# A change to a kernel

A Trainium2 kernel in raw Bass. Each change is traced through the code before it is run; then its result is given, and at the end why.

## The inputs

From the reference program:

~~~python
D_MODEL = 1024
BATCH = 1
SEQ = 256
DEPTH = 2
HEAD_DIM = 64
LRU_WIDTH = D_MODEL // 2
LRU_BLOCKS = LRU_WIDTH // HEAD_DIM
SB_HEADS = D_MODEL // 256
FOX_HEADS = D_MODEL // 256
SB_WIDTH = SB_HEADS * HEAD_DIM
FOX_WIDTH = FOX_HEADS * HEAD_DIM
D_MIX = LRU_WIDTH + SB_WIDTH + FOX_WIDTH
CONV_WIDTH = 4
LRU_C = 8.0
D_FF = 2816
Q_BLOCK = 128
N_SUB = 3
EPS = 1e-6
SPLIT_SIZES = (LRU_WIDTH, LRU_WIDTH,
               SB_WIDTH, SB_WIDTH, SB_WIDTH,
               FOX_WIDTH, FOX_WIDTH, FOX_WIDTH,
               FOX_HEADS)
N_IN = sum(SPLIT_SIZES)
SPLIT_POINTS = tuple(int(v) for v in np.cumsum(SPLIT_SIZES)[:-1])
CHUNK = 64
NEG_INF = -1e30
N_MIXERS = 4
GROUP_W = D_MODEL // N_MIXERS
D_MIX_2 = N_MIXERS * GROUP_W
POOL_WINDOWS = (2, 4, 8, 16)
N_POOL_GROUPS = len(POOL_WINDOWS)
POOL_GROUP = GROUP_W // N_POOL_GROUPS
CA_HEADS = GROUP_W // HEAD_DIM
CA_LEFT_CHUNKS = 8
CA_MAX_REL = 256
CA_REL_SIZE = CHUNK + CA_MAX_REL
SA_HEADS = GROUP_W // HEAD_DIM
def setup_inputs(seed=0):
    out = dict(first_inputs(seed))
    for name, value in second_inputs(seed + 1).items():
        if name != "x":
            out[name + "_2"] = value
    return out
def setup_inputs(seed=0):
    import zlib
    import numpy as np
    out = dict(_drawn_inputs(seed))
    spreads = {}
    factors = {'b_rgate': 8.0,
     'b_igate': 8.0,
     'g_mix_2': 3.311,
     'pool_scale_2': 4.66,
     'ca_rel_2': 2.877,
     'mla_g_cq_2': 8.0,
     'mla_g_ckv_2': 7.61,
     'g_group_2': 4.321,
     'g_ffn_2': 4.576}
    for name, (base, spread) in spreads.items():
        noise = np.random.default_rng([zlib.crc32(name.encode()), seed]).standard_normal(out[name].shape)
        drawn = base * np.exp(spread * noise) if base else spread * noise
        out[name] = jnp.asarray(drawn.astype(out[name].dtype))
    for name, factor in factors.items():
        out[name] = (out[name] * factor).astype(out[name].dtype)
    return out
~~~

## The kernel

This version passes the check below. Parts that the changes do not touch are left out, as marked.

~~~python
from contextlib import ExitStack
import numpy as np
import concourse.bass as bass
from concourse import mybir
F32 = mybir.dt.float32
F32R = mybir.dt.float32r
ALU = mybir.AluOpType
ACT = mybir.ActivationFunctionType
AX = mybir.AxisListType
D = 1024
S = 256
KD = 8
# ... lines 13 to 20 left out
TOPK = 64
GELU_C = 0.7978845608028654
LNEXP = "natural_log_exp_and_others"
def columns(spec):
    at, out = 0, {}
    for name, n in spec:
        out[name] = at
        at += n
    return out, at
CONST_SPEC = [("ident", 128), ("ones", 128), ("eps", 1), ("one", 1), ("bd", 128), ("ntri", 128), ("partner", 96), ("rev", 128), ("cos", 256), ("sin", 256),
              ("cnt", 512), ("causal", 128), ("nones", 128), ("chunk", 256), ("sbpos", 128), ("sb01", 128),
              ("onehot", 320)]
CONST, NCONST = columns(CONST_SPEC)
FIRST = CONST["bd"]
VEC_SPEC = [("c", 8), ("c2", 8), ("gfinal", 8), ("t5", 4)]
for _l in range(2):
    VEC_SPEC += [(f"bada{_l}", 72), (f"gnorm{_l}", 24), (f"convw{_l}", 16), (f"convb{_l}", 4), (f"br{_l}", 4),
                 (f"bi{_l}", 4), (f"lam{_l}", 4), (f"gmix{_l}", 8), (f"gqk{_l}", 2), (f"bf{_l}", 1),
                 (f"bmod{_l}", 48), (f"g2mix{_l}", 8), (f"gcq{_l}", 2), (f"gckv{_l}", 1),
                 (f"ggroup{_l}", 8), (f"gffn{_l}", 8), (f"wf{_l}", 32)]
VEC, NVEC = columns(VEC_SPEC)
SUBS = [("ffn", 0, 0), ("mix1", 0, 1), ("ffn", 0, 2), ("ffn", 1, 0), ("mix1", 1, 1), ("ffn", 1, 2),
        ("mix2", 0, 0), ("ffn", 0, 1), ("mix2", 1, 0), ("ffn", 1, 1)]
NSUB = len(SUBS)
NTICK = {"ffn": 33, "mix1": 14, "mix2": 14}
FIRST_ADA = 8
ADA_N = (21, 3, 20, 20, 3, 20, 3, 20, 2, 0)
NADA = 120
FFN_AT = {n: j for j, n in enumerate(n for n in range(NSUB) if SUBS[n][0] == "ffn")}
ATT0 = {1: 0, 4: 2, 6: 4, 8: 10}
# ... lines 51 to 60 stand in the diff
    if SUBS[n][0] == "ffn":
        at = [q for q in halves if q * NTICK["ffn"] // len(halves) == t]
    else:
        at = [q for q in halves if ADA_AT[SUBS[n][0]][q // 2] == t]
    return [(first + q // 2, q % 2) for q in at]
def build(nc, A):
    ctx = ExitStack()
    with ctx:
        def sb(name, shape, dtype=F32):
            return ctx.enter_context(nc.sbuf_tensor(name, shape, dtype))
        def sem(name):
            return ctx.enter_context(nc.semaphore(name))
        PS = ctx.enter_context(nc.psum_tensor("PS", [128, 8, 512], F32))
        ring = sb("ring", [128, NSLOT, SLOT])
        X = sb("X", [128, KD, S])
        HH = sb("HH", [128, KD, S], F32R)
        HL = sb("HL", [128, KD, S], F32R)
        WH = sb("WH", [128, NSPLIT, HALF], F32R)
        WL = sb("WL", [128, NSPLIT, HALF], F32R)
        WFH = sb("WFH", [128, 2, 32], F32R)
        WFL = sb("WFL", [128, 2, 32], F32R)
        SQ = sb("SQ", [128, KD, S])
        CN = sb("CN", [128, NCONST])
        VC = sb("VC", [128, NVEC])
        MOD = sb("MOD", [128, 240])
        AB = sb("AB", [128, 96])
        SM_ = sb("SMALL", [128, 160])
        R = sb("R", [128, S])
        CB = sb("CB", [128, 2, D])
        SCR_N = 22284
# ... lines 91 to 107 left out
        s_proj = sem("s_proj")
# ... lines 109 to 123 left out
        s_o, s_oss, s_od, s_ot, s_oh, s_ol = (sem("s_" + k) for k in ("o", "oss", "od", "ot", "oh", "ol"))
        s_op2, s_xp = sem("s_op2"), sem("s_xp")
# ... lines 126 to 140 left out
        for n, (kind, l, j) in enumerate(SUBS):
            UNIT0.append(len(units))
            if kind == "mix1":
                units += [(A[f"win{l}"][i], HALF) for i in range(8)] + [(A[f"winv{l}"][i], HALF) for i in range(2)]
                units += [(A[f"wout{l}"][i], HALF) for i in range(4)]
            elif kind == "mix2":
# ... lines 147 to 153 left out
        loads = [("ada", i) for i in range(FIRST_ADA)] + [("unit", 0)]
        for n in range(NSUB):
            for t in range(NTICK[SUBS[n][0]]):
                if UNIT0[n] + t + 1 < len(units):
                    loads.append(("unit", UNIT0[n] + t + 1))
                loads += [("ada", i) for i, j in ada_halves(n, t) if j == 0]
        place = {load: p for p, load in enumerate(loads)}
        def ada_source(i):
            return (f"ada{i // 36}", i % 36) if i < 72 else (f"mod{(i - 72) // 24}", (i - 72) % 24)
# ... lines 163 to 236 left out
        assert Scratch.at <= SCR_N - 512
        CAK = SQ[:, 0:4, :]
        OT = [SQ[:, 4 + i, :] for i in range(4)]
        OUT = SCR[:, 0:2048].rearrange("p (t d) -> p t d", t=2)
        stat = [SM_[:, 32 + 16 * i:48 + 16 * i] for i in range(4)]
        spl = SM_[:, 96:112]
        ca = SM_[:, 0:16]
        def ca_of(j):
            return SM_[:, j:j + 1]
        cb = SM_[:, 16:32]
        def softmax_of(t):
            return v3(P_SM[t], 4)
        def softmax2_of(a, t):
            n = 128 * (t + 1)
            return P2_SM[a % 2][:, 0:4 * n].rearrange("p (h k) -> p h k", h=4)
        def score_bank(n, b, t):
            w = 128 * (t + 1)
            return PS[:, b:b + t + 1, :].rearrange("p a s -> p (a s)").rearrange("p (h k) -> p h k", h=4)
        def depth_of(n):
            return NF if SUBS[n][0] == "ffn" else KD
        def down_half(n):
            return 2 * UNIT0[n + 1] - KD * depth_of(n) // 8
        def ends_in(n, u):
            kt = depth_of(n)
            return [c for c in range(KD) if (kt * c + kt - 1) // 16 == u]
        def summed(n, c):
            last = depth_of(n) * (c + 1) - 1
            if last % 8 == 7:
                return s_half, down_half(n) + last // 8 + 1
            return s_op, 6 * FFN_AT[n] + c + 1 - (c > 3)
# ... lines 267 to 276 stand in the diff
            return f"gmix{SUBS[n][1]}" if SUBS[n][0] == "mix1" else f"ggroup{SUBS[n][1]}"
        block = ctx.enter_context(nc.Block())
        @block.sync
        def _(e):
            e.dma_start(VC[:, :], A["vecs"]).then_inc(s_vec, 16)
            e.dma_start(CN[:, 0:FIRST], A["consts"][:, 0:FIRST]).then_inc(s_const, 16)
            e.dma_start(x_rows, A["x"].rearrange("(t p) d -> p t d", p=128)).then_inc(s_xload, 16)
            for p, (kind, i) in enumerate(loads):
                if p >= NSLOT:
                    was, j = loads[p - NSLOT]
                    if was == "ada":
                        e.wait_ge(s_mod, j + 1)
                    else:
                        e.wait_ge(s_lo, 2 * j + 2)
                if kind == "ada":
                    name, j = ada_source(i)
                    e.dma_start(ring[:, p % NSLOT, :], A[name][j]).then_inc(s_slot[p % NSLOT], 16)
                else:
                    source, n = units[i]
                    e.dma_start(ring[:, p % NSLOT, 0:2 * n], source).then_inc(s_slot[p % NSLOT], 16)
                if p == 14:
                    e.dma_start(CN[:, FIRST:], A["consts"][:, FIRST:]).then_inc(s_const_rest, 16)
            for t in range(2):
                for g in range(2):
                    e.wait_ge(s_proj, 40 + 2 * t + g + 1)
                    e.dma_start(A["out"][128 * t:128 * t + 128, 512 * g:512 * g + 512],
                                OUT[:, t, 512 * g:512 * g + 512]).then_inc(s_out, 16)
            e.wait_ge(s_out, 64)
        @block.gpsimd
        def _(e):
# ... lines 307 to 317 left out
            for n, (kind, l, _) in enumerate(SUBS):
                if kind == "mix1":
                    e.wait_ge(s_hl, 8 * n + 1)
                    e.dma_start(SW1[:, :], A[f"gates{l}"]).then_inc(s_gates, 16)
                if kind == "mix2":
# ... lines 323 to 346 left out
        def _(e):
# ... lines 348 to 374 left out
            def columns(n, u, b, freed, between=None):
                if freed:
                    e.wait_ge(s_proj, PROJ0[n] + freed)
                cols(2 * UNIT0[n] + 2 * u, n, PS[:, b, 0:256], u == 0)
                if between:
                    between()
                cols(2 * UNIT0[n] + 2 * u + 1, n, PS[:, b, 256:512], False)
            def tokens(n, u, b, freed, between):
                e.wait_ge(s_proj, PROJ0[n] + freed)
                for i in range(2):
                    h = 2 * UNIT0[n] + 2 * u + i
                    wh, wl = (v3(w, 4) for w in half_of(h))
                    e.wait_ge(s_hi, h + 1)
                    for t in range(2):
                        out, q = PS[:, b, 256 * t:256 * t + 256], slice(128 * t, 128 * t + 128)
                        for k in range(4):
                            mm(out, HH[:, 4 * i + k, q], wh[:, k, :], start=i == 0 and t == 0 and k == 0, stop=False, skip=True)
                            mm(out, HL[:, 4 * i + k, q], wh[:, k, :], start=False, stop=False, skip=True)
                    e.wait_ge(s_lo, h + 1)
                    for t in range(2):
                        out, q = PS[:, b, 256 * t:256 * t + 256], slice(128 * t, 128 * t + 128)
                        for k in range(4):
                            last = mm(out, HH[:, 4 * i + k, q], wl[:, k, :], start=False, stop=i == 1 and k == 3, skip=True)
                    last.then_inc(s_half, 1)
                    if i == 0:
                        between()
            def turned_out(n, o):
                e.wait_ge(s_od, o + 1)
                if o > OUT0[n]:
                    e.wait_ge(s_ol, o)
                for c in range(2):
# ... lines 406 to 412 stand in the diff
                    if r == 0 and c >= 2:
                        e.wait_ge(s_xp, m8 + c - 1)
                    if r == 1 and c in (2, 3):
                        e.wait_ge(s_xp, m8 + c + 5)
                    if r == 1 and c >= 4:
                        e.wait_ge(s_x, 8 * n + c - 3)
                    for j, k in enumerate(ks):
                        i = len(ks) * c + j
                        h = hr + i // 8
                        wh, wl = (v3(w, KD) for w in half_of(h))
                        if i % 8 == 0:
                            e.wait_ge(s_hi, h + 1)
                        if c == 0 and SUBS[n][0] == "mix1" and k < 4:
                            e.wait_ge(s_gnl, 4 * SUBS[n][1] + k + 1)
                        elif c == 0:
                            e.wait_ge(s_ol, tile_ready(n, k))
                        mm(out, wh[:, i % 8, :], YH[:, k, :], start=j == 0, stop=False)
                        mm(out, wh[:, i % 8, :], YL[:, k, :], start=False, stop=False)
                        if i % 8 == 0:
                            e.wait_ge(s_lo, h + 1)
                        last = mm(out, wl[:, i % 8, :], YH[:, k, :], start=False, stop=j == len(ks) - 1)
                        if i % 8 == 7:
                            last.then_inc(s_half, 1)
                        elif j == len(ks) - 1:
                            last.then_inc(s_op2, 1)
                    for step in between.get(c, ()):
                        step()
            def out_proj(n, xh, xl, ready):
                kt = depth_of(n)
                h0 = down_half(n)
# ... lines 443 to 474 left out
            def mixer1(n):
                l = SUBS[n][1]
                a0, r0, p0, o0 = ATT0[n], TR0[n], PROJ0[n], OUT0[n]
# ... lines 478 to 494 left out
                def head_sums():
                    e.wait_ge(s_fxsq, l + 1)
                    e.wait_ge(s_fabs, l + 1)
                    for k in range(4):
                        last = mm(PS[:, 6 + k // 2, 256 * (k % 2):256 * (k % 2) + 256], bd, v3(FSQ, 4)[:, k, :])
                    last.then_inc(s_fxss, 1)
# ... lines 501 to 510 left out
                def fox_turn(t):
                    e.wait_ge(s_aex, a0 + t + 1)
                    for kt in range(t + 1):
                        r = t + kt
                        if r == 1:
                            e.wait_ge(s_gnr, l + 1)
                        if r == 2:
                            e.wait_ge(s_apt, r0 + 1)
                        for h in range(4):
                            last = e.transpose(PS[:, 6 + r % 2, 128 * h:128 * h + 128], softmax_of(t)[:, h, 128 * kt:128 * kt + 128], ident)
                        last.then_inc(s_atr, 1)
                def fox_values():
                    e.wait_ge(s_apt, r0 + 3)
                    e.wait_ge(s_proj, p0 + 9)
# ... lines 525 to 530 left out
                def stick_scores(p):
                    e.wait_ge(s_aex, a0 + p + 1)
                    for h in (2 * p, 2 * p + 1):
                        z = PS[:, 2 + h, 0:384]
                        mm(z[:, 0:256], SBK[:, h, 0:128], SBQ[:, p, :], start=True, stop=False, skip=True)
                        last = mm(z[:, 256:384], SBK[:, h, 128:256], SBQ[:, p, 128:256], start=False, stop=False, skip=True)
                    last.then_inc(s_z, 1)
                def stick_sums(p):
                    e.wait_ge(s_zs, 2 * l + p + 1)
                    for h in (2 * p, 2 * p + 1):
                        c, s_ = PS[:, 2 + h, 0:384], SBS[p][:, h % 2, :]
                        mm(c, ntri, s_, start=False, stop=False, skip=True)
                        mm(c[:, 128:256], nones, s_[:, 256:384], start=False, stop=False, skip=True)
                        last = mm(v3(c, 3)[:, 0:3:2, :], ident,
                                  const("sbpos").rearrange("p (o k) -> p o k", o=1).to_broadcast([128, 2, 128]),
                                  start=False, stop=True, skip=True)
                    last.then_inc(s_cum, 1)
                def stick_values(t):
                    e.wait_ge(s_ze, 2 * l + 2)
                    e.wait_ge(s_proj, p0 + 10)
                    for h in range(4):
                        for kt in range(t + 1):
                            q = 128 * (t + kt)
                            last = mm(PS[:, 2 + t, 64 * h:64 * h + 64], SBL[h // 2][:, h % 2, q:q + 128], SBV[:, kt, 64 * h:64 * h + 64],
                                      start=kt == 0, stop=kt == t)
                    last.then_inc(s_spv, 1)
                def recurrence_sums():
                    e.wait_ge(s_gnsq, l + 1)
                    for k in range(4):
                        last = mm(PS[:, 7, 0:256], ones, GT[:, k, :], start=k == 0, stop=k == 3)
                    last.then_inc(s_gnss, 1)
                def beside_sbv():
                    fox_turn(1)
                    stick_scores(1)
                    stick_sums(0)
                columns(n, 0, 0, 0)
                columns(n, 1, 1, 0)
                columns(n, 2, 0, 1, lambda: (gate(0), gate(1)))
                columns(n, 3, 1, 2, lambda: (gate(2), gate(3)))
# ... lines 570 to 576 stand in the diff
                e.wait_ge(s_fsel, 32)
# ... lines 578 to 597 stand in the diff
                    sum_square(n + 1, c)
            def bias_of_distance():
                mm(PS[0:4, 0, 0:320], VC[0:32, VEC["t5"]:VEC["t5"] + 4], const("onehot", None, 32)).then_inc(s_t5mm, 1)
            def mixer2(n):
                l = SUBS[n][1]
                h0 = 2 * UNIT0[n]
                a0, r0, p0, o0 = ATT0[n], TR0[n], PROJ0[n], OUT0[n]
                def latent(u, b, freed):
                    e.wait_ge(s_proj, p0 + freed)
                    out = PS[:, b, 0:256]
                    for i in range(2):
                        h = h0 + 2 * u + i
                        wh, wl = (v3(w, 4) for w in half_of(h))
                        e.wait_ge(s_hi, h + 1)
                        for k in range(4):
                            mm(out, wh[:, k, :], HH[:, 4 * i + k, :], start=i == 0 and k == 0, stop=False)
                            mm(out, wh[:, k, :], HL[:, 4 * i + k, :], start=False, stop=False)
                        e.wait_ge(s_lo, h + 1)
                        for k in range(4):
                            last = mm(out, wl[:, k, :], HH[:, 4 * i + k, :], start=False, stop=i == 1 and k == 3)
                        last.then_inc(s_half, 1)
                def index_scores(t, g):
                    m = 128 * (t + 1)
                    per = 512 // m
                    u = 6 * l + (g if t == 0 else 2 + g)
                    if u >= 6 * l + 2:
                        e.wait_ge(s_relu, u - 1)
                    for j in range(per):
                        h = g * per + j
                        last = mm(PS[:, 4 + u % 2, m * j:m * j + m], IQ[:, h // 2, 128 * t:128 * t + 128], IK[:, h % 2, 0:m])
# ... lines 628 to 708 left out
                def attend(a, t, r, o, of):
                    e.wait_ge(s_apt, r)
                    if o > o0:
                        e.wait_ge(s_o, o)
# ... lines 713 to 717 left out
                def pooled(t, o):
                    e.wait_ge(s_poolw, 32 * (l + 1))
                    e.wait_ge(s_pmix, l + 1)
                    e.wait_ge(s_o, o)
# ... lines 722 to 730 left out
                columns(n, 0, 0, 0)
                columns(n, 1, 1, 0)
                columns(n, 2, 0, 1)
                columns(n, 3, 1, 2)
                e.wait_ge(s_proj, p0 + 3)
# ... lines 736 to 742 left out
                e.wait_ge(s_proj, p0 + 4)
# ... lines 744 to 748 left out
                columns(n, 5, 1, 4, beside_saq)
                latent_sums()
                columns(n, 6, 0, 5, lambda: (keys(), values_of_latent()))
# ... lines 752 to 764 left out
                def beside_cak():
                    pooled(1, o0 + 3)
                    turn(a0 + 2, 0, r0 + 3)
                    turned_out(n, o0 + 1)
                    attend(a0 + 2, 0, r0 + 4, o0 + 4, of_sa)
                    turned_out(n, o0 + 2)
                    sa_score(a0 + 3, 1)
                columns(n, 7, 1, 6, beside_caq)
                attend(a0, 0, r0 + 1, o0, of_mla)
                tokens(n, 8, 0, 7, beside_cav)
                attend(a0 + 1, 1, r0 + 3, o0 + 2, of_mla)
                turned_out(n, o0)
                columns(n, 9, 1, 8, beside_cak)
                turned_out(n, o0 + 3)
                turn(a0 + 3, 1, r0 + 4)
                turned_out(n, o0 + 4)
                e.wait_ge(s_toe_ca, 64 * (l + 1))
                e.wait_ge(s_proj, p0 + 10)
# ... lines 783 to 787 left out
                turned_out(n, o0 + 5)
                out_round(n, 0, {
                    1: (lambda: turned_out(n, o0 + 6),),
                    2: (lambda: turn(a0 + 5, 1, r0 + 7),),
                    4: (lambda: attend(a0 + 5, 1, r0 + 9, o0 + 7, of_ca),),
                    6: (lambda: turned_out(n, o0 + 7),),
# ... lines 794 to 812 left out
            for n, (kind, l, _) in enumerate(SUBS):
                if n == 1:
                    e.wait_ge(s_const_rest, 16)
                if kind == "mix1":
                    mixer1(n)
                elif kind == "mix2":
# ... lines 819 to 832 left out
        def _(e):
# ... lines 834 to 840 left out
            def hi(u):
                if u >= len(units):
                    return
                w = units[u][1]
                e.wait_ge(*landed(("unit", u)))
                for i in (2 * u, 2 * u + 1):
                    if i >= NSPLIT:
                        e.wait_ge(s_half, i - NSPLIT + 1)
                    e.activation(half_of(i)[0], slot_of(("unit", u))[:, w * (i % 2):w * (i % 2) + w], ACT.Copy).then_inc(s_hi, 1)
# ... lines 850 to 861 left out
            def down(n):
                for u in range(NTICK[SUBS[n][0]])[-depth_of(n) // 2:]:
                    hi(UNIT0[n] + u + 1)
                    for c in ends_in(n, u - (NTICK[SUBS[n][0]] - depth_of(n) // 2)):
                        e.wait_ge(s_x, 8 * n + c + 1)
                        square(n + 1, c)
            def ffn(n):
                j = FFN_AT[n]
                for f in range(NF):
                    hi(UNIT0[n] + f + 1)
# ... lines 872 to 883 left out
            def tile_scale(n, o):
                ss, rs = SM_[:, 112 + o % 2:113 + o % 2], SM_[:, 114 + o % 2:115 + o % 2]
                e.wait_ge(s_o, o + 1)
# ... lines 887 to 889 left out
            def tile_out(n, o):
                at, t = OTILES[SUBS[n][0]][o - OUT0[n]]
# ... lines 892 to 896 left out
            def mixer1(n):
                l = SUBS[n][1]
                u0, h0 = UNIT0[n], 2 * UNIT0[n]
                a0, r0, p0, o0 = ATT0[n], TR0[n], PROJ0[n], OUT0[n]
                def projected(u, out, b, scale=1.0):
                    e.wait_ge(s_half, h0 + 2 * u + 2)
                    e.activation(out, pair(b), ACT.Copy, scale=scale).then_inc(s_proj, 1)
# ... lines 904 to 910 left out
                def stick_logs(p):
                    z, l_ = PS[:, 2 + 2 * p:4 + 2 * p, 0:384], SBL[p]
                    e.wait_ge(s_z, 2 * l + p + 1)
                    step(e.activation(l_, z, ACT.Abs))
                    step(e.activation(l_, l_, ACT.Exp, scale=-1.0))
                    e.activation(l_, l_, ACT.Ln, bias=one, scale=1.0).then_inc(s_zl, 1)
# ... lines 917 to 930 left out
                hi(u0 + 1)
                e.wait_ge(s_zero1, 4)
                projected(0, LX[:, 0:2, 3:259], 0)
                hi(u0 + 2)
                projected(1, LX[:, 2:4, 3:259], 1)
                hi(u0 + 3)
                gate_out(0)
                gate_out(1)
                projected(2, LG[:, 0:2, :], 0)
                hi(u0 + 4)
                gate_out(2)
                gate_out(3)
                projected(3, LG[:, 2:4, :], 1)
                e.wait_ge(s_proj, p0 + 4)
                e.activation(GT, LG, ACT.Square).then_inc(s_gelusq, 1)
                hi(u0 + 5)
                e.wait_ge(s_sig, 4 * l + 4)
                e.wait_ge(s_prep, 1)
                for i in range(4):
                    c = 8 * l + i
                    e.activation(TT[:, i, :], G[:, i, 0, :], ACT.Tanh, scale=spl[:, c:c + 1])
                e.wait_ge(s_gelup, l + 1)
                e.activation(GT, GT, ACT.Sigmoid, scale=2.0 * GELU_C).then_inc(s_lrut, 1)
                projected(4, FXR[:, 0:2, :], 0)
                hi(u0 + 6)
                lnexp()
                for i in range(4):
                    c = 8 * l + i
                    last = e.activation(AA[:, i, :], G[:, i, 0, :], ACT.Exp, scale=spl[:, c + 4:c + 5])
                last.then_inc(s_lrue, 1)
                e.wait_ge(s_fabs, l + 1)
                step(e.activation(F1, F1, ACT.Exp, scale=-1.0))
                e.activation(F1, F1, ACT.Ln, bias=one[0:4, :], scale=1.0).then_inc(s_fln, 1)
# ... lines 964 to 973 stand in the diff
                step(e.activation(sq, ms, ACT.Ln, bias=eps, scale=1.0 / 64))
                e.activation(sq, sq, ACT.Exp, scale=-0.5).then_inc(s_fxr, 1)
                projected(6, SBQ, 0, 0.125)
                hi(u0 + 8)
                e.wait_ge(s_ylru, l + 1)
                e.activation(GT, LG, ACT.Square).then_inc(s_gnsq, 1)
                e.wait_ge(s_half, h0 + 16)
                spread(SBK, 1).then_inc(s_proj, 1)
# ... lines 982 to 994 stand in the diff
                for k in range(4):
                    e.wait_ge(s_gny, 4 * l + k + 1)
                    e.activation(YH[:, k, :], LG[:, k, :], ACT.Copy).then_inc(s_gnh, 1)
                stick_weights(0)
# ... lines 999 to 1012 stand in the diff
                for c in range(KD):
                    e.wait_ge(s_x, 8 * n + c + 1)
                    square(n + 1, c)
            def mixer2(n):
                l = SUBS[n][1]
                u0, h0 = UNIT0[n], 2 * UNIT0[n]
                a0, r0, p0, o0 = ATT0[n], TR0[n], PROJ0[n], OUT0[n]
                def landed_in(u):
                    e.wait_ge(s_half, h0 + 2 * u + 2)
                def projected(u, out, b, scale=1.0):
                    landed_in(u)
                    e.activation(out, pair(b), ACT.Copy, scale=scale).then_inc(s_proj, 1)
                def by_head(dst, b):
                    src = pair(b)
                    e.activation(dst[0:64, 0:4:2, :], src[0:64, :, :], ACT.Copy)
                    return e.activation(dst[0:64, 1:4:2, :], src[64:128, :, :], ACT.Copy)
                def positive(t, g):
                    m = 128 * (t + 1)
                    per = 512 // m
                    u = 6 * l + (g if t == 0 else 2 + g)
                    e.wait_ge(s_tk, u + 1)
                    rl = RL[t][:, 0:8 * m].rearrange("p (h k) -> p h k", h=8)
                    e.activation(rl[:, g * per:(g + 1) * per, :], v3(PS[:, 4 + u % 2, :], per), ACT.Relu).then_inc(s_relu, 1)
                def exponents2(a, t, scale, turns):
                    p3, s3, st = softmax2_of(a, t), score_bank(n, 2, t), stat[a % 2]
                    at = 4 if a < a0 + 2 else 0
                    e.wait_ge(s_amx, a + 1)
                    e.wait_ge(s_atr, turns)
                    for h in range(4):
# ... lines 1042 to 1049 left out
                hi(u0 + 1)
                projected(0, IQ[:, 0:2, :], 0)
                hi(u0 + 2)
                projected(1, IQ[:, 2:4, :], 1)
                hi(u0 + 3)
# ... lines 1055 to 1060 left out
                e.activation(SAK[64:128, 1, :], PS[0:64, 0, 0:256], ACT.Copy).then_inc(s_proj, 1)
                hi(u0 + 4)
# ... lines 1063 to 1066 left out
                e.activation(MSQ[:, 0:2, :], pair(1), ACT.Square).then_inc(s_proj, 1)
# ... lines 1068 to 1072 left out
                hi(u0 + 5)
                landed_in(4)
                e.activation(MSQ[:, 2, :], PS[:, 0, 0:256], ACT.Square).then_inc(s_msq, 1)
                e.activation(CKV, PS[:, 0, 0:256], ACT.Copy).then_inc(s_proj, 1)
# ... lines 1077 to 1080 left out
                hi(u0 + 6)
# ... lines 1082 to 1089 left out
                hi(u0 + 7)
# ... lines 1091 to 1095 left out
                hi(u0 + 8)
# ... lines 1097 to 1100 left out
                hi(u0 + 9)
# ... lines 1102 to 1107 left out
                hi(u0 + 10)
# ... lines 1109 to 1120 left out
                e.activation(CAK[64:128, 1:4:2, :], src[64:128, :, :], ACT.Copy).then_inc(s_proj, 1)
                hi(u0 + 11)
# ... lines 1123 to 1132 left out
                hi(u0 + 12)
# ... lines 1134 to 1137 left out
                hi(u0 + 13)
                tile_out(n, o0 + 7)
                hi(u0 + 14)
# ... lines 1141 to 1154 left out
            hi(0)
            for n, (kind, l, _) in enumerate(SUBS):
# ... lines 1157 to 1164 left out
                if kind == "mix1":
                    mixer1(n)
                elif kind == "mix2":
# ... lines 1168 to 1171 left out
            for t in range(2):
                for g in range(2):
                    e.wait_ge(s_xt, 8 + 2 * t + g + 1)
                    e.activation(OUT[:, t, 512 * g:512 * g + 512], PS[:, 2 * t + g, :], ACT.Copy).then_inc(s_proj, 1)
        @block.vector
        def _(e):
# ... lines 1178 to 1189 left out
            def lo(u):
                if u >= len(units):
                    return
                w = units[u][1]
                taken.append(("unit", u))
                for i in (2 * u, 2 * u + 1):
                    wh, wl = half_of(i)
                    e.wait_ge(s_hi, i + 1)
                    tt(wl, slot_of(("unit", u))[:, w * (i % 2):w * (i % 2) + w], wh.bitcast(F32), ALU.subtract).then_inc(s_lo, 1)
            def ada_half(i, j):
                if j == 0:
                    taken.append(("ada", i))
                    e.wait_ge(*landed(("ada", i)))
                bias = vec(f"bada{i // 36}", 2 * (i % 36) + j) if i < 72 else vec(f"bmod{(i - 72) // 24}", 2 * ((i - 72) % 24) + j)
                w = slot_of(("ada", i))[:, D * j:D * j + D]
# ... lines 1205 to 1208 left out
            def ada(n, t):
                for i, j in ada_halves(n, t):
                    ada_half(i, j)
# ... lines 1212 to 1226 left out
            def gates(n):
                gcol = MOD[:, 24 * n + 16:24 * n + 24]
                e.wait_ge(s_mod, 12 * n + 12)
                if n < 6 and SUBS[n][0] == "ffn":
                    step(ts(gcol, gcol, 1.0, 0.5, ALU.add, ALU.mult))
                elif n < 6:
                    step(ts(gcol, gcol, 1.0, None, ALU.add, None))
# ... lines 1234 to 1238 left out
            def down(n):
                kind = SUBS[n][0]
                gates(n)
                first = NTICK[kind] - depth_of(n) // 2
                for t in range(first, NTICK[kind]):
                    lo(UNIT0[n] + t + 1)
                    for c in ends_in(n, t - first):
                        residual(n, c)
                    ada(n, t)
            def ffn(n):
                j = FFN_AT[n]
                for f in range(NF):
                    lo(UNIT0[n] + f + 1)
# ... lines 1252 to 1255 left out
                    ada(n, f)
# ... lines 1257 to 1290 left out
            def tile_rest(n, o):
                at, t = OTILES[SUBS[n][0]][o - OUT0[n]]
# ... lines 1293 to 1298 left out
            def partial(n, c):
                e.wait_ge(*summed2(n, 0, c))
                stt(X[:, c, :], out_bank2(0, c), MOD[:, 24 * n + 16 + c:24 * n + 17 + c], X[:, c, :], ALU.mult,
                    ALU.add).then_inc(s_xp, 1)
            def mixer1(n):
                l = SUBS[n][1]
                u0 = UNIT0[n]
                a0, r0, p0, o0 = ATT0[n], TR0[n], PROJ0[n], OUT0[n]
                cw, cbv = VEC[f"convw{l}"], VEC[f"convb{l}"]
                F0, F1 = FT[0:4, 0, :], FT[0:4, 1, :]
                def conv(i):
                    e.wait_ge(s_proj, p0 + i // 2 + 1)
# ... lines 1311 to 1327 left out
                def fox_tile(t):
# ... lines 1329 to 1332 left out
                    tt(v3(OT[t], 4), v3(PS[:, 6 + t, 0:256], 4),
                       st[:, 12:16].rearrange("p (h o) -> p h o", o=1).to_broadcast([128, 4, 64]), ALU.mult).then_inc(s_o, 1)
                def stick_tile(t):
                    e.wait_ge(s_spv, 2 * l + t + 1)
                    e.tensor_copy(OT[2 + t], PS[:, 2 + t, 0:256]).then_inc(s_o, 1)
                def stick_softplus(p):
                    s_ = SBS[p]
                    e.wait_ge(s_zl, 2 * l + p + 1)
                    step(stt(s_, PS[:, 2 + 2 * p:4 + 2 * p, 0:384], 0.0, SBL[p], ALU.max, ALU.add))
                    for h in range(2):
                        diag = v3(s_[:, h, :], 3)[:, 0:3:2, :]
                        last = tt(diag, diag, const("sb01").rearrange("p (o k) -> p o k", o=1).to_broadcast([128, 2, 128]), ALU.mult)
                    last.then_inc(s_zs, 1)
                lo(u0 + 1)
                ada(n, 0)
                lo(u0 + 2)
                conv(0)
                conv(1)
                lo(u0 + 3)
                conv(2)
                conv(3)
                lo(u0 + 4)
                ada(n, 3)
                e.wait_ge(s_gelusq, l + 1)
                step(ts(GT, GT, 0.044715, 1.0, ALU.mult, ALU.add))
                tt(GT, GT, LG, ALU.mult).then_inc(s_gelup, 1)
                lo(u0 + 5)
                e.wait_ge(s_sig, 4 * l + 4)
                tt(U, U, G[:, :, 1, :], ALU.mult)
                e.wait_ge(s_wf, l + 1)
                step(ts(F0, PS[0:4, 6, 0:256], VC[0:4, VEC[f"bf{l}"]:VEC[f"bf{l}"] + 1], None, ALU.add, None))
                stt(F1, F0, -1.0, F0, ALU.mult, ALU.max).then_inc(s_fabs, 1)
# ... lines 1365 to 1371 stand in the diff
                stt(TT, q, 1.0, TT, ALU.add, ALU.mult).then_inc(s_om, 1)
                e.wait_ge(s_fln, l + 1)
                step(stt(F0, F0, 0.0, F1, ALU.min, ALU.subtract))
                step(e.tensor_tensor_scan(F1, F0, F0, 0.0, ALU.add, ALU.bypass))
                e.wait_ge(s_zero1, 4)
                every = F1.rearrange("p (o s) -> p o s", o=1).to_broadcast([4, 4, 256])
                ts(FK[64:68, :, :], every, -1.0, None, ALU.mult, None)
                ts(FQ[96:100, :, :], every, 1.0, None, ALU.mult, None).then_inc(s_F, 1)
                e.wait_ge(s_mult, l + 1)
                step(tt(TT, TT, U, ALU.mult))
                for i in range(3):
                    e.tensor_tensor_scan(U[:, i, :], AA[:, i, :], TT[:, i, :], 0.0, ALU.mult, ALU.add)
                step(e.tensor_tensor_scan(U[:, 3, :], AA[:, 3, :], TT[:, 3, :], 0.0, ALU.mult, ALU.add))
                lo(u0 + 7)
                tt(LG, U, GT, ALU.mult).then_inc(s_ylru, 1)
                head_norms()
                lo(u0 + 8)
                maxima(0)
                maxima(1)
                lo(u0 + 9)
                e.wait_ge(s_gnr, l + 1)
# ... lines 1393 to 1398 stand in the diff
                    e.wait_ge(s_gnh, 4 * l + k + 1)
                    tt(YL[:, k, :], LG[:, k, :], YH[:, k, :].bitcast(F32), ALU.subtract).then_inc(s_gnl, 1)
                fox_tile(0)
                fox_tile(1)
                lo(u0 + 11)
                diagonal(n, o0)
# ... lines 1405 to 1425 stand in the diff
                    e.wait_ge(*summed2(n, 1, c))
                    stt(X[:, c, :], out_bank2(1, c), MOD[:, 24 * n + 16 + c:24 * n + 17 + c], X[:, c, :], ALU.mult,
                        ALU.add).then_inc(s_x, 1)
            def mixer2(n):
                l = SUBS[n][1]
                u0 = UNIT0[n]
                a0, r0, p0, o0 = ATT0[n], TR0[n], PROJ0[n], OUT0[n]
                rq = SM_[:, 118:120]
                def index_sum(t):
                    m = 128 * (t + 1)
                    rl = RL[t][:, 0:8 * m].rearrange("p (h k) -> p h k", h=8)
                    sc = SC[t][:, 0:m]
                    e.wait_ge(s_sav, l + 1)
                    for h in range(8):
                        e.wait_ge(s_relu, 6 * l + (h // 4 + 1 if t == 0 else 3 + h // 2))
                        ins = stt(sc, rl[:, h, :], IW[:, t, h:h + 1], chunk_of[t] if h == 0 else sc, ALU.mult, ALU.add)
                        if h < 7:
                            step(ins)
                    ins.then_inc(s_wsum, 1)
                def largest(t, rounds):
                    m = 128 * (t + 1)
                    m8 = stat[2 + t][:, 0:8]
                    for r in rounds:
                        src = SC[t][:, 0:m] if r == 0 else WK[t][:, 0:m]
                        if r == 0:
                            e.wait_ge(s_wsum, 2 * l + t + 1)
                        step(e.max(m8, src))
                        step(e.match_replace(WK[t][:, 0:m], m8, src, LOWEST))
                def selected(t):
# ... lines 1455 to 1458 left out
                def key_turn():
                    cos, sin = const("cos"), const("sin")
                    k1, k2 = ROT[64:96, 0:256], ROT[64:96, 256:512]
                    e.wait_ge(s_proj, p0 + 3)
# ... lines 1463 to 1492 left out
                def attended2(a, o):
# ... lines 1494 to 1498 left out
                    tt(v3(OT[o % 4], 4), v3(PS[:, 6, 0:256], 4),
                       st[:, 12:16].rearrange("p (h o) -> p h o", o=1).to_broadcast([128, 4, 64]), ALU.mult).then_inc(s_o, 1)
                def pooled(t, o):
                    e.wait_ge(s_poolmm, 2 * l + t + 1)
                    tile_free(o)
                    tt(OT[o % 4], PS[:, 6, 0:256], PSR, ALU.mult).then_inc(s_o, 1)
                def pool_sums(part):
                    cnt = v3(const("cnt"), 2)
                    if part == 0:
                        e.wait_ge(s_zero2, 9)
                        e.wait_ge(s_proj, p0 + 7)
# ... lines 1510 to 1523 left out
                lo(u0 + 1)
                ada(n, 0)
                lo(u0 + 2)
                ada(n, 1)
                lo(u0 + 3)
                ada(n, 2)
                lo(u0 + 4)
# ... lines 1531 to 1533 left out
                lo(u0 + 5)
# ... lines 1535 to 1537 left out
                lo(u0 + 6)
                latent_norm()
                largest(0, (3, 4, 5))
                lo(u0 + 7)
# ... lines 1542 to 1544 left out
                lo(u0 + 8)
# ... lines 1546 to 1551 left out
                lo(u0 + 9)
# ... lines 1553 to 1563 left out
                lo(u0 + 10)
# ... lines 1565 to 1571 left out
                lo(u0 + 11)
# ... lines 1573 to 1580 left out
                gates(n)
                partial(n, 0)
                lo(u0 + 12)
                partial(n, 1)
                tile_rest(n, o0 + 6)
                partial(n, 2)
                partial(n, 3)
                attended2(a0 + 5, o0 + 7)
                partial(n, 4)
                diagonal(n, o0 + 7)
                partial(n, 5)
                lo(u0 + 13)
                partial(n, 6)
                tile_rest(n, o0 + 7)
                partial(n, 7)
                lo(u0 + 14)
                e.wait_ge(s_xp, 8 * MIX_AT[n] + 8)
# ... lines 1598 to 1613 left out
            lo(0)
            for n, (kind, l, _) in enumerate(SUBS):
# ... lines 1616 to 1618 left out
                if kind == "mix1":
                    mixer1(n)
                elif kind == "mix2":
# ... lines 1622 to 1671 left out
def lay_out(a):
# ... lines 1673 to 1691 left out
    for l in range(2):
# ... lines 1693 to 1709 left out
        out[f"ada{l}"] = turned(a["w_ada"][l])
# ... lines 1711 to 1722 left out
        out[f"wout{l}"] = np.concatenate([blocks(wo[list(ks)].reshape(-1, 1024)) for ks in ROUNDS["mix1"]])
# ... lines 1724 to 1728 left out
        out[f"gates{l}"] = np.ascontiguousarray(g.transpose(2, 0, 1, 3)).reshape(128, 1024)
# ... lines 1730 to 1755 left out
        out[f"wout2_{l}"] = np.concatenate([blocks(w[list(ks)].reshape(-1, 1024)) for ks in ROUNDS["mix2"]])
# ... lines 1757 to 1782 left out
~~~

## The check

Each version is built for the chip and then run in the instruction-level simulator with its race detector on. The run must end, and the outputs must be finite and agree with the reference within bounds. A version can fail by a data race, a semaphore race, a deadlock, NaN or inf, wrong values, a read of memory that it has not written, or a refusal by the build. The simulator fills memory that was never written with NaN and refuses most reads of bytes that still belong to an earlier tile.

## Change 1, to the kernel above

~~~diff
--- before.py
+++ after.py
@@ -51,10 +51,10 @@
 TR0 = {1: 0, 4: 3, 6: 6, 8: 15}
 MIX_AT = {1: 0, 4: 1, 6: 2, 8: 3}
 PROJ0 = {1: 0, 4: 10, 6: 20, 8: 30}
-ROUNDS = {"mix1": ((0, 1, 2, 3, 6, 7), (4, 5)), "mix2": ((6, 7, 0, 1, 4, 5), (2, 3))}
+ROUNDS = {"mix1": ((0, 1, 2, 3), (6, 7, 4, 5)), "mix2": ((6, 7, 0, 1, 4, 5), (2, 3))}
 OTILES = {"mix1": ((6, 0), (6, 1), (4, 0), (4, 1)), "mix2": ((6, 0), (0, 0), (6, 1), (0, 1), (4, 0), (4, 1), (2, 0), (2, 1))}
 OUT0 = {1: 0, 4: 4, 6: 8, 8: 16}
-ADA_AT = {"mix1": (0, 3, 5), "mix2": (0, 1, 2)}
+ADA_AT = {"mix1": (0, 3, 8), "mix2": (0, 1, 2)}
 def ada_halves(n, t):
     first = FIRST_ADA + sum(ADA_N[:n])
     halves = range(2 * ADA_N[n])
@@ -267,10 +267,13 @@
         def tile_ready(n, k):
             return OUT0[n] + max(i for i, (at, _) in enumerate(OTILES[SUBS[n][0]]) if at == k - k % 2) + 1
         def summed2(n, r, c):
-            last = (6 * c + 5, 49 + 2 * c)[r]
+            k, k0 = (len(ROUNDS[SUBS[n][0]][i]) for i in (r, 0))
+            last = (k0 * KD if r else 0) + k * c + k - 1
             if last % 8 == 7:
                 return s_half, down_half(n) + last // 8 + 1
-            return s_op2, 12 * MIX_AT[n] + 6 * r + c + 1 - (c > 3)
+            if SUBS[n][0] == "mix1":
+                return s_op2, 8 * SUBS[n][1] + 4 * r + c // 2 + 1
+            return s_op2, 16 + 12 * SUBS[n][1] + 6 * r + c + 1 - (c > 3)
         def out_bank2(r, c):
             return PS[:, ((0, 1), (2, 3, 0, 1))[r][c % (2, 4)[r]], 0:256]
         def gains_of(n):
@@ -406,7 +409,7 @@
                     last = mm(PS[:, 7, 256 + 128 * c:384 + 128 * c], OT[o % 4][:, 128 * c:128 * c + 128], DG[o % 2])
                 last.then_inc(s_ot, 1)
             def out_round(n, r, between):
-                ks, hr = ROUNDS[SUBS[n][0]][r], down_half(n) + 6 * r
+                ks, hr = ROUNDS[SUBS[n][0]][r], down_half(n) + r * len(ROUNDS[SUBS[n][0]][0])
                 m8 = 8 * MIX_AT[n]
                 for c in range(KD):
                     out = out_bank2(r, c)
@@ -570,7 +573,8 @@
                 forget()
                 columns(n, 4, 0, 3)
                 columns(n, 5, 1, 4)
-                columns(n, 6, 0, 5, head_sums)
+                columns(n, 6, 0, 5)
+                head_sums()
                 columns(n, 7, 1, 6)
                 e.wait_ge(s_fox, l + 1)
                 e.wait_ge(s_F, l + 1)
@@ -578,20 +582,21 @@
                 e.wait_ge(s_sig, 4 * l + 4)
                 fox_score(0)
                 fox_score(1)
-                e.wait_ge(s_proj, p0 + 7)
-                tokens(n, 8, 0, 7, lambda: (recurrence_sums(), fox_turn(0)))
-                e.wait_ge(s_proj, p0 + 8)
-                stick_scores(0)
+                def beside_fxv():
+                    e.wait_ge(s_proj, p0 + 8)
+                    stick_scores(0)
+                    recurrence_sums()
+                    fox_turn(0)
+                tokens(n, 8, 0, 7, beside_fxv)
                 tokens(n, 9, 1, 8, beside_sbv)
                 fox_values()
                 stick_sums(1)
-                turned_out(n, o0)
-                turned_out(n, o0 + 1)
-                stick_values(0)
-                stick_values(1)
                 out_round(n, 0, {
-                    1: (lambda: turned_out(n, o0 + 2),),
-                    2: (lambda: turned_out(n, o0 + 3),),
+                    0: (lambda: e.wait_ge(s_proj, p0 + 10),),
+                    1: (lambda: turned_out(n, o0), lambda: turned_out(n, o0 + 1)),
+                    2: (lambda: stick_values(0), lambda: stick_values(1)),
+                    5: (lambda: turned_out(n, o0 + 2), lambda: turned_out(n, o0 + 3)),
+                    7: (lambda: e.wait_ge(s_o, o0 + 4),),
                 })
                 out_round(n, 1, {c: (lambda c=c: sum_square(n + 1, c - 3),) for c in range(3, KD)})
                 for c in range(KD - 3, KD):
@@ -964,10 +969,10 @@
                 e.wait_ge(s_om, l + 1)
                 e.activation(TT, TT, ACT.Sqrt).then_inc(s_mult, 1)
                 projected(5, FXR[:, 2:4, :], 1)
-                hi(u0 + 7)
                 sq = v3(FSQ, 4)
                 e.wait_ge(s_proj, p0 + 6)
                 e.activation(sq, FXR, ACT.Square).then_inc(s_fxsq, 1)
+                hi(u0 + 7)
                 lnexp()
                 e.wait_ge(s_fxss, l + 1)
                 ms = v3(PS[:, 6:8, :].rearrange("p a s -> p (a s)"), 4)
@@ -982,13 +987,13 @@
                 hi(u0 + 9)
                 exponents(0)
                 exponents(1)
+                stick_logs(0)
                 e.wait_ge(s_gnss, l + 1)
                 step(e.activation(GT[:, 0, :], PS[:, 7, 0:256], ACT.Ln, bias=eps, scale=1.0 / 512))
                 e.activation(GT[:, 0, :], GT[:, 0, :], ACT.Exp, scale=-0.5).then_inc(s_gnr, 1)
                 by_keys(0)
                 projected(8, FXV, 0)
                 hi(u0 + 10)
-                stick_logs(0)
                 by_keys(1)
                 by_keys(2)
                 stick_logs(1)
@@ -999,14 +1004,14 @@
                 projected(9, SBV, 1)
                 tile_scale(n, o0)
                 tile_scale(n, o0 + 1)
+                hi(u0 + 11)
                 stick_weights(1)
-                hi(u0 + 11)
                 tile_out(n, o0)
                 tile_out(n, o0 + 1)
+                hi(u0 + 12)
                 tile_scale(n, o0 + 2)
                 tile_scale(n, o0 + 3)
                 tile_out(n, o0 + 2)
-                hi(u0 + 12)
                 tile_out(n, o0 + 3)
                 hi(u0 + 13)
                 hi(u0 + 14)
@@ -1365,7 +1370,6 @@
                 e.wait_ge(s_lrut, l + 1)
                 tt(GT, GT, LG, ALU.mult)
                 lo(u0 + 6)
-                ada(n, 5)
                 q = G[:, :, 0, :]
                 e.wait_ge(s_lrue, l + 1)
                 step(tt(q, AA, AA, ALU.mult))
@@ -1393,6 +1397,7 @@
                 for k in range(4):
                     stt(LG[:, k, :], LG[:, k, :], vec(f"gmix{l}", k), GT[:, 0, :], ALU.mult, ALU.mult).then_inc(s_gny, 1)
                 stick_softplus(0)
+                ada(n, 8)
                 lo(u0 + 10)
                 stick_softplus(1)
                 for k in range(4):
@@ -1405,21 +1410,23 @@
                 diagonal(n, o0 + 1)
                 tile_rest(n, o0)
                 tile_rest(n, o0 + 1)
+                gates(n)
+                partial(n, 0)
+                partial(n, 1)
+                lo(u0 + 12)
+                partial(n, 2)
                 stick_tile(0)
                 stick_tile(1)
-                gates(n)
+                partial(n, 3)
                 diagonal(n, o0 + 2)
+                partial(n, 4)
                 diagonal(n, o0 + 3)
-                partial(n, 0)
-                lo(u0 + 12)
+                partial(n, 5)
+                partial(n, 6)
                 tile_rest(n, o0 + 2)
-                partial(n, 1)
                 tile_rest(n, o0 + 3)
-                for c in range(2, 6):
-                    partial(n, c)
+                partial(n, 7)
                 lo(u0 + 13)
-                partial(n, 6)
-                partial(n, 7)
                 lo(u0 + 14)
                 e.wait_ge(s_xp, 8 * MIX_AT[n] + 8)
                 for c in range(KD):
~~~

### Trace

1. The diff in order.
 - `ROUNDS["mix1"]` becomes `((0,1,2,3),(6,7,4,5))`, which alters k-tiles per output round and the `wout` layout. `ADA_AT["mix1"]` moves a ring load and its use from tick 5 to tick 8.
 - `summed2`: thresholds on `s_half` and `s_op2`. `out_round`: `hr`, the first weight half of a round.
 - PE `mixer1`: `head_sums` moves after `columns(n, 6, ...)`. `beside_fxv` does stick scores, recurrence sums and a fox turn inside `tokens(n, 8, ...)`. The `turned_out` and `stick_values` calls move into the `between` of round 0 (banks 0, 1, 2, 3, 7).
 - ScalarE: `hi(u0+7)`, `stick_logs(0)`, `hi(u0+11)` and `hi(u0+12)` move.
 - VectorE: `ada(n, 5)` becomes `ada(n, 8)`. `partial`, `stick_tile`, `diagonal` and `tile_rest` are interleaved anew around `lo(u0+12)`.

2. Weight halves. Each mix1 round has 4×8 = 32 blocks, so 4 halves. `down_half` = 2·UNIT0[n+1] − 8 = h0+20. Round 0 uses h0+20..23 and round 1 uses h0+24..27, from `hr` = down_half + 4. For mix2, `hr` is down_half + 6, as before. `wout` is concatenated from `ROUNDS` round by round; `blocks` itself is left out. The indices close.

3. `summed2`. Mix1, r=0: last = 4c+3, which is 7 mod 8 for odd c, giving `s_half` h0+20+1 at c=1 and h0+20+2 at c=3. Even c increments `s_op2`, 4 per round and 8 per layer, so the threshold 8l+4r+c//2+1 gives 1, 2, 3, 4 for c=0, 2, 4, 6. The mix1 subs both precede the mix2 subs, so mix2 starts from 16. With lengths 6 and 2 it increments 6 per round, skipping c=3 and c=7; 16+12l+6r+c+1−(c>3) matches. This closes.

4. Banks. Round 0 alternates banks 0 and 1. Is bank 0 free at c=0? `fox_values` waits `s_proj` p0+9, after `projected(8, FXV, 0)`. Bank 1 is written at c=1, after the step at key 0 waits p0+10. Round 1 starts in banks 2 and 3, which `stick_tile` reads; key 7 waits `s_o` o0+4, so those reads are finished. Its c=2 and c=3 wait `s_xp` m8+7 and m8+8, the reads by `partial(6)` and `partial(7)`. No collision is found here.

5. `head_sums` and `hi(u0+7)`. ScalarE issues the `s_fxsq` square before `hi(u0+7)`. PE finishes unit u0+6 using `hi(u0+6)`, then runs `head_sums`, which releases `s_fxss`. No cycle appears there.

6. `beside_fxv`. It waits p0+8, which ScalarE gives by `spread(SBK, 1).then_inc(s_proj, 1)` before `exponents(0)`. `stick_scores(0)` needs `s_aex` a0+1 from `exponents(0)`, which precedes `stick_logs(0)`, so the wait on `s_z` there can be met. `recurrence_sums` waits `s_gnsq`, issued earlier still. `fox_turn(0)` needs only `s_aex`. These waits close.

7. Ada order. Loads at tick 8 are unit u0+9, then the ada tile. VectorE does `lo(u0+9)`, `ada(n, 8)`, `lo(u0+10)`: the same ring order. `gates(1)` needs `s_mod` 24, while 8+21 tiles are already scheduled before that sub. This closes.

8. Round 0 from its start, for n=1, l=0, o0=0, m8=0. PE does c=0, waits p0+10, does c=1, then `turned_out(0)` and `turned_out(1)`. The latter contains `if o > OUT0[n]: e.wait_ge(s_ol, o)`, so it needs `s_ol` ≥ 1. VectorE runs `tile_rest(n, o0)` before `gates(n)`, so this is reachable. PE c=2 waits `s_xp` 1, from `partial(0)`, itself released by the `s_op2` of c=0. `stick_values` needs `s_ze` 2 from `stick_weights(1)`, before ScalarE's `tile_out`. PE c=3 waits `s_xp` 2; `partial(1)` precedes `lo(u0+12)`. NSPLIT is left out; if it is 4, `hi(u0+12)` needs half h0+21, which c=3 ends without needing `lo(u0+12)`. No cycle up to there.

9. Middle of the round. VectorE: `partial(2)`, both `stick_tile`, `partial(3)`, `diagonal(o0+2)`, `partial(4)`, `diagonal(o0+3)`, `partial(5)`, `partial(6)`, `tile_rest(o0+2)`. PE c=4 waits `s_xp` 3 and c=5 waits `s_xp` 4, from `partial(2)` and `partial(3)`; c=4 releases `partial(4)` and c=5 releases `partial(5)`. These proceed.

10. After c=5 PE takes key 5: `5: (lambda: turned_out(n, o0 + 2), lambda: turned_out(n, o0 + 3))`. `turned_out(2)` waits `s_od` 3 and `s_ol` 2; both tile rests 0 and 1 are done, so it goes. `turned_out(3)` waits `s_od` 4, which `diagonal(o0+3)` supplies, and `s_ol` ≥ 3. Who brings `s_ol` to 3? The body of `tile_rest` is left out, but `tile_ready` returns OUT0 + index + 1 and is the `s_ol` threshold, so tile o takes the count to o+1. The third increment therefore belongs to `tile_rest(n, o0 + 2)`.

11. Can VectorE reach that call? It sits after `partial(6)`, whose first line is `e.wait_ge(*summed2(n, 0, c))`. For c=6, last = 27, 27 % 8 = 3, so it waits `s_op2` ≥ 0+0+3+1 = 4. The fourth `s_op2` increment is on the last matmul of c=6. PE issues c=6 only after the steps of c=5 return, that is after `turned_out(3)` has passed its `s_ol` wait.

12. The cycle: PE stands at `s_ol` ≥ 3 before c=6; VectorE stands at `s_op2` ≥ 4 before `tile_rest(o0+2)`. Could another increment rescue either? `s_op2` has had c=0, 2, 4, that is 3. `s_ol` has had tiles 0 and 1, that is 2. No other printed site supplies them. In the old order `tile_rest(o0+2)` followed `partial(0)` alone and `turned_out(o0+3)` came after c=2, so the loop did not exist.

13. Remaining place: round 1. It waits `s_ol` o0+2 for k=6, 7 and o0+4 for k=4, 5, and these would match `tile_ready`, but execution does not arrive.

14. Weighing. The halves, counts and banks followed closed. The crossed waits at c=5/c=6 against `partial(6)`/`tile_rest(o0+2)` hold on every schedule, since both engines' waits sit in program order, and they are met in the first mix1 sub. The Trainium skill's hang page names an unsatisfiable set of semaphore waits as a usual cause of a hang. The forecast is a deadlock.

Verdict before the run: it deadlocks (chance of passing: 3 in 100).

### Result

The version deadlocked.

~~~text
DeadlockException: Deadlock detected!
simulate(): machine quiescent with 25 timeline(s) still parked — deadlock:
  core 0 I-16113: parked on SemWait { wait: SyncWait { sync_type: semaphore, id: 211, ant_name: Some("s_ot"), wait_mode: sem_ge_imm, wait_value: Some(4), wait_reg: None }, receive_overhead_ns: 8 }
  core 0 I-19243: parked on SemWait { wait: SyncWait { sync_type: semaphore, id: 214, ant_name: Some("s_op2"), wait_mode: sem_ge_imm, wait_value: Some(4), wait_reg: None }, receive_overhead_ns: 7 }
  core 0 I-221: parked on SemWait { wait: SyncWait { sync_type: semaphore, id: 116, ant_name: Some("s_lo"), wait_mode: sem_ge_imm, wait_value: Some(94), wait_reg: None }, receive_overhead_ns: 0 }
[cut]
~~~

## Trying a fix

Steps 10 to 12 found it. The message's `s_op2` wait for 4 is `partial(n, 6)`; its `s_ot` wait for 4 is `tile_out(n, o0 + 3)`, which lacks the second turn at key 5. `s_lo` 94 fits the sync engine waiting on `lo(u0 + 13)`. The `s_ol` wait is in the cut part. A repair must put `tile_rest(n, o0 + 2)` before `partial(n, 6)`.

~~~diff
--- before.py
+++ after.py
@@ -1423,6 +1423,6 @@
                 diagonal(n, o0 + 3)
                 partial(n, 5)
+                tile_rest(n, o0 + 2)
                 partial(n, 6)
-                tile_rest(n, o0 + 2)
                 tile_rest(n, o0 + 3)
                 partial(n, 7)
~~~

After c=5 the first turn lets `tile_out(n, o0 + 2)` run, then `tile_rest(n, o0 + 2)` brings `s_ol` to 3. The second turn and c=6 follow, and `partial(n, 6)` has its count. Round 1 then finds `s_ol` at `o0 + 4`. No count changes, and the tile's columns k=4, 5 are unread in round 0. What remains is a second fault in the moved banks, scratch or ring order, which the deadlock may have hidden in left-out lines. Chance of passing: 86 in 100.

The patched version passed the check.

The pass confirms that the exchange removes the deadlock and that no second fault lay behind it in the simulator; the version was not run on a chip. It cures the fault and keeps the rest of the change. It gives up no overlap, since with `turned_out(n, o0 + 3)` at key 5 `partial(n, 6)` could never have run ahead of `tile_rest(n, o0 + 2)`. By the code, moving `turned_out(n, o0 + 3)` to key 6 would also serve, unproven, so the sentence that a repair must move `tile_rest(n, o0 + 2)` was too strong. That the `s_ol` wait is in the cut part was inferred; the printed lines do not show it. Giving `s_ot` 4 to `tile_out` guessed at its left-out body.

## Why change 1 failed

The deciding rule comes from the code: two in-order queues must not each wait for an increment that the other issues later. Before the change, `turned_out(n, o0 + 3)` stood after c=2 and `tile_rest(n, o0 + 2)` after `partial(n, 0)`, which needs c=0 alone, and `lo(u0 + 12)`, which with NSPLIT at 4 needs nothing beyond c=2. So the tile's hand-over did not wait on a block behind `turned_out(n, o0 + 3)`. A chip would hang too; the Trainium skill's page "Debugging Trainium Hangs" names unsatisfiable semaphore waits as a cause (not run).

The trace in hindsight. The forecast was right, and steps 10 to 12 decided it. One detail is false: step 1 gives the `between` of round 0 as banks 0, 1, 2, 3, 7, but its keys are values of c, and the diff has 0, 1, 2, 5, 7. Step 10 uses the right key, so the forecast is not touched. The patched version leaves the ring order, the halves and the `ADA_AT` move as they were, and its pass settles those doubts for the simulator. Step 8 supposed NSPLIT to be 4, a left-out value, and step 10 inferred the `s_ol` counts from `tile_ready`, the body of `tile_rest` being left out; neither guess is contradicted by the runs.

To carry over. When helper steps are moved into the gaps of an accumulation round, write each queue's waits in order beside the other queue's and check that no step placed before block c needs an increment that the consumer issues only after block c.
